# A change to a kernel

A Trainium2 kernel in raw Bass. Each change is traced through the code before it is run; then its result is given, and at the end why.

## The inputs

From the reference program:

~~~python
D_MODEL = 1024
BATCH = 1
SEQ = 256
DEPTH = 2
N_META = 16
GRID_W = 64
BLOCK = 128
FRONT_PAD = BLOCK - N_META
EPS = 1e-6
D_FF = 4 * D_MODEL
A_HEADS = 4
A_DK = 128
A_DV = 128
A_CHUNK = 64
A_CONV = 5
A_QKW = A_HEADS * A_DK
A_VW = A_HEADS * A_DV
B_HEADS = 8
B_KV = 2
B_HD = 64
B_WIN = 128
B_QW = B_HEADS * B_HD
B_KVW = B_KV * B_HD
C_HEADS = 8
C_KV = 2
C_HD = 128
C_QW = C_HEADS * C_HD
C_KVW = C_KV * C_HD
ROPE_THETA = 10000.0
MIX_AB = A_VW + B_QW
AB_SIZES = (A_QKW, A_QKW, A_VW, A_VW, 2 * A_HEADS, 2 * A_HEADS, B_QW, B_KVW, B_KVW)
IN_AB = sum(AB_SIZES)
IN_C = C_QW + 2 * C_KVW
N_MEM = 256
NEG_INF = -1e30
HEAD_DIM = 64
ROPE_DIM = HEAD_DIM // 4
ROPE_THETA_2 = 500000.0
A_HEADS_2 = 8
A_WIDTH = A_HEADS_2 * HEAD_DIM
MOBA_BLOCK = 256
MOBA_TOPK = 3
MOBA_QCHUNK = 32
B_GROUPS = 8
B_WIDTH = B_GROUPS * HEAD_DIM
GMLP_CHUNK = 128
GLA_HEADS = 4
GLA_DK = (D_MODEL // 2) // GLA_HEADS
GLA_DV = D_MODEL // GLA_HEADS
GLA_LOWRANK = 16
GLA_TAU = 16.0
GLA_CHUNK = 64
def setup_inputs(seed=0):
    out = dict(first_inputs(seed))
    for name, value in second_inputs(seed + 1).items():
        if name != "x":
            out[name + "_2"] = value
    return out
def setup_inputs(seed=0):
    import zlib
    import numpy as np
    out = dict(_drawn_inputs(seed))
    spreads = {}
    factors = {'attn_norm_g': 3.498,
     'a_out_norm_g': 5.881,
     'b_q_norm_g': 8.0,
     'b_k_norm_g': 8.0,
     'b_sink': 8.0,
     'c_q_norm_g': 8.0,
     'c_k_norm_g': 8.0,
     'norm_mix_2': 3.08,
     'norm_mem_q_2': 8.0,
     'norm_mem_kv_2': 8.0,
     'norm_ffn_2': 3.991,
     'ev_q_gain_2': 8.0,
     'ev_k_gain_2': 8.0,
     'ev_b_s_2': 8.0,
     'ev_ln_g_2': 8.0,
     'ev_ln_b_2': 8.0,
     'od_b_g_2': 8.0,
     'od_o_gain_2': 7.978,
     'xa_q_gain_2': 8.0,
     'xa_k_gain_2': 8.0}
    for name, (base, spread) in spreads.items():
        noise = np.random.default_rng([zlib.crc32(name.encode()), seed]).standard_normal(out[name].shape)
        drawn = base * np.exp(spread * noise) if base else spread * noise
        out[name] = jnp.asarray(drawn.astype(out[name].dtype))
    for name, factor in factors.items():
        out[name] = (out[name] * factor).astype(out[name].dtype)
    return out
~~~

## The kernel

This version passes the check below. Parts that the changes do not touch are left out, as marked.

~~~python
from contextlib import ExitStack
import numpy as np
import concourse.bass as bass
from concourse import mybir
F32, F32R, I32 = mybir.dt.float32, mybir.dt.float32r, mybir.dt.int32
ALU, ACT, AX = mybir.AluOpType, mybir.ActivationFunctionType, mybir.AxisListType
P = 128
D = 1024
KD = D // P
NMETA, SEQ, GRID_W = 16, 256, 64
T = NMETA + SEQ
REAL = slice(NMETA, T)
TILES = [(0, NMETA), (NMETA, NMETA + P), (NMETA + P, T)]
WINDOW = 128
BLOCK = 512
HALF = BLOCK // 2
# ... lines 17 to 21 left out
UNIT = BLOCK
# ... lines 23 to 26 left out
def shape_constants():
# ... lines 28 to 68 left out
    for m, (a, b) in enumerate(TILES):
# ... lines 70 to 72 left out
    def pack(named):
        at, place = 0, {}
        for name, table in named.items():
            place[name] = (at, table.shape[1])
            at += table.shape[1]
# ... lines 78 to 85 stand in the diff
        return (into, width, x[rows, c:c + width].rearrange("(k p) n -> p k n", p=P))
    def add(name, blocks, **more):
        nonlocal at
        phases[name] = Phase(at, blocks, **more)
        at += len(blocks)
    x = w["w_in_ab"][0]
    add("ab_qkvz", [[cols(x, c)] for c in range(0, 2048, BLOCK)])
    add("ab_qb", [[cols(x, 2064)]])
    add("ab_kvb", [[cols(x, 2576, 256), cols(x, 2048, 128, into=256)]])
    add("ab_out", [[cols(w["w_out_ab"][0], c)] for c in (0, BLOCK)])
    def relu_mlp(layer):
        up = w["w_ff1"][layer].rearrange("(k p) (g n) -> g p k n", p=P, n=UNIT)
        down = w["w_ff2"][layer].rearrange("(g k p) n -> g p k n", p=P, k=UNIT // P)
        blocks = [[(0, BLOCK, up[0])]]
        for i in range(N_UNITS):
            if i + 1 < N_UNITS:
                blocks.append([(0, BLOCK, up[i + 1])])
            blocks.append([(None, 0, down[i])])
        add(f"mlp{layer}", blocks, up=up, down=down)
# ... lines 105 to 119 stand in the diff
        add(f"x_out{layer}", [[cols(w["xa_w_out_2"][layer], c)] for c in (0, BLOCK)])
        gu, down = w["ffn_w_gu_2"][layer], w["ffn_w_down_2"][layer]
        blocks = []
        for c in range(0, D_FF2, HALF):
            blocks.append([cols(gu, c, HALF), cols(gu, D_FF2 + c, HALF, into=HALF)])
            if c % UNIT == 0 and c >= UNIT:
                blocks.append([(None, 0, down[c - UNIT:c].rearrange("(k p) n -> p k n", p=P))])
        blocks.append([(None, 0, down[D_FF2 // UNIT * UNIT:].rearrange("(k p) n -> p k n", p=P))])
        add(f"swiglu{layer}", blocks)
    for layer in range(2):
        second(layer)
    return phases, at
# ... lines 132 to 139 left out
def program(nc, w, out):
    phases, n_blocks = weight_plan(w)
    (_, C), (_, E) = shape_constants()
    (cw, ew) = (sum(n for _, n in C.values()), sum(n for _, n in E.values()))
    with ExitStack() as ctx:
        def sb(name, shape, dtype=F32):
            return ctx.enter_context(nc.sbuf_tensor(name, shape, dtype))
# ... lines 147 to 154 stand in the diff
        cst = sb("cst", [P, cw])
        early = sb("early", [P, 2048])
        gains = sb("gains", [P, 8 * len(NORMS)])
        late = sb("late", [P, N_LATE_ROWS])
        rs = sb("rs", [P, T])[:]
        rs_tok = sb("rs_tok", [P, 3])[:]
        rs_mem, rs_mem_tok = sb("rs_mem", [P, SEQ])[:], sb("rs_mem_tok", [P, 2])[:]
        squares, square_sum = sb("squares", [P, 2, T]), sb("square_sum", [P, T])
        work = sb("work", [P, 2656])
        att = sb("att", [P, 1856])
        mx = sb("mx", [P, 14304])
        small = sb("small", [P, 768])
        psum = [ctx.enter_context(nc.psum_tensor(f"ps{i}", [P, 512], F32)) for i in range(8)]
        tile_bank, b4, b5, b6, b7 = psum[:4], psum[4], psum[5], psum[6], psum[7]
        def area(tensor, at, *shape):
            n = int(np.prod(shape))
            ap = tensor[:, at:at + n]
# ... lines 172 to 176 left out
        def table(name):
            at, n = C[name]
            return cst[:, at:at + n]
        def early_table(name):
            at, n = E[name]
            return early[:, at:at + n]
        ident, ones, blk64, eps = table("ident"), table("ones"), table("blk64"), table("eps")
        memory = area(early, 0, KD, SEQ)
# ... lines 185 to 217 left out
        mq, mk, mv = area(mx, 4096, 4, SEQ), area(mx, 5120, 4, SEQ), area(mx, 6144, 2, BLOCK)
        gu, gv, gt = area(mx, 7168, 4, SEQ), area(mx, 8192, 2, BLOCK), area(mx, 9216, 2, BLOCK)
        ws_rows, ws_t = gt, area(mx, 10240, 8, P)
        ln_g, ln_b, b_s = area(mx, 11264, BLOCK), area(mx, 11776, BLOCK), area(mx, 12288, 4, P)
# ... lines 222 to 226 left out
        wg1, wg2 = area(small, 300, KD, 16), area(mx, 13312, BLOCK)
# ... lines 228 to 233 left out
        raw_in = [sem("raw_in0"), sem("raw_in1")]
        high_split, low_split = sem("high_split"), sem("low_split")
        tile_summed, tile_read = sem("tile_summed"), sem("tile_read")
# ... lines 237 to 248 left out
        dve_step, act_step, out_sent = sem("dve_step"), sem("act_step"), sem("out_sent")
        M = {n: sem(n) for n in (
            "conv_done d_copied d_cum d_cum_read d_diff d_dm d_egr d_first d_gate_exp d_gates d_gk d_kdec "
            "d_ks d_n d_nb d_o d_o_read d_r d_rows d_s d_s_read d_turned d_v d_vnew d_w d_w_copied d_x d_y "
# ... lines 253 to 279 stand in the diff
            n = x["chunks"].stop - x["chunks"].start
            return b7[x["parts"], 0:n * P].rearrange("p (c q) -> p c q", q=P)[:, :, 0:x["nq"]]
        def g_out(c):
# ... lines 283 to 315 left out
        def _(sp):
            sp.dma_start(x_rows, w["x"][0].rearrange("(m p) d -> p m d", p=P)).then_inc(x_in, 16)
            sp.dma_start(meta_rows[0:NMETA], w["meta_tokens"]).then_inc(x_in, 16)
# ... lines 319 to 325 stand in the diff
                    if wide[b]:
                        target = slot.rearrange("p (k two) n -> p k (two n)", two=2)[:, 0:chunks]
                    else:
                        target = slot[:, 0:chunks, into:into + width]
                    sp.dma_start(target, source).then_inc(raw_in[b % 2], 16)
            for name, ph in phases.items():
                if ph.up is not None:
                    load(ph.first, ph.blocks[0])
                    with sp.Fori(0, (N_UNITS - 2) // LOOP_UNITS) as g:
                        load(ph.first + 1, [(0, BLOCK, ph.up[2 * g + 1])], g)
                        load(ph.first + 2, [(None, 0, ph.down[2 * g])], g)
                        load(ph.first + 3, [(0, BLOCK, ph.up[2 * g + 2])], g)
                        load(ph.first + 4, [(None, 0, ph.down[2 * g + 1])], g)
                    for i in range(ph.n - 3, ph.n):
                        load(ph.first + i, ph.blocks[i])
                else:
                    for i, loads in enumerate(ph.blocks):
                        load(ph.first + i, loads)
# ... lines 344 to 364 stand in the diff
                if tile_at[b] + t >= 4:
                    pe.wait_ge(tile_read, looped(tile_at[b] + t - 3, LOOP_TILES, g))
            def block_t(b, x, ts, ready=None, norm=None, g=None):
# ... lines 368 to 387 stand in the diff
                        at_k = 4 * (unit % 2) + k
                        pe.matmul(tile_bank[t % 4][:, 0:n], hi[:, k, cols], a_hi[:, at_k, ts], start=k == 0, stop=False)
                        pe.matmul(tile_bank[t % 4][:, 0:n], hi[:, k, cols], a_lo[:, at_k, ts], start=False, stop=False)
                        mm = pe.matmul(tile_bank[t % 4][:, 0:n], lo[:, k, cols], a_hi[:, at_k, ts], start=False,
                                       stop=k == chunks - 1)
                    mm.then_inc(tile_summed, 1)
# ... lines 394 to 403 stand in the diff
                n = norms[0]
                norms[0] += 1
                pe.wait_ge(sum_added, 8 * (n + 1))
# ... lines 407 to 409 left out
            def norm_turn(source, starts):
# ... lines 411 to 413 left out
                for i, s in enumerate(starts):
# ... lines 415 to 433 left out
            def head_norms(units, swap=None):
                base, r0 = hn[0], ropes[0]
                for i, (tiles, n, matrix) in enumerate(units):
# ... lines 437 to 443 left out
            at = [0]
            def attention(units):
                base, split0, n = at[0], op[0], len(units)
                def scores(i):
# ... lines 448 to 450 left out
                    for c, (q, k) in enumerate(zip(x["q"], x["k"])):
# ... lines 452 to 454 left out
                def turn(i):
# ... lines 456 to 459 left out
                    for c, (rows, first, _) in enumerate(x["keys"]):
# ... lines 461 to 463 left out
                def values(i):
# ... lines 465 to 468 left out
                    for r in range(nv):
                        for c, (rows, _, vs) in enumerate(x["keys"]):
# ... lines 471 to 482 left out
                at[0] += n
# ... lines 484 to 488 left out
            def mlp_relu(name, ts):
                first, ready = phases[name].first, hidden_ready()
                base = op[0]
                block_t(first, u, ts, ready=ready, norm=ts)
# ... lines 493 to 502 left out
            def mlp_swiglu(name, ts):
                b, ready = phases[name].first, hidden_ready()
                base = op[0]
                for i in range(D_FF2 // HALF):
                    block_t(b, u, ts, ready=ready if i == 0 else None, norm=ts if i == 0 else None)
# ... lines 508 to 513 left out
            def hidden_ready():
                op[0] += KD
                return op[0] - KD
            def gated_delta():
                for i, (m, source) in enumerate(delta_turns()):
# ... lines 519 to 528 left out
                for c, (s, e) in enumerate(TILES):
# ... lines 530 to 537 left out
                for j, (c, d) in enumerate(BATCHES):
# ... lines 539 to 581 left out
                for j, (c, d, first, lastone) in enumerate(SCAN):
# ... lines 583 to 635 left out
            def linear_attention():
                pe.wait_ge(wg_in, 16)
                for i in range(2 * KD):
                    mm = pe.matmul(b4[0:16, 0:SEQ], wg1[:, i % KD], u[i // KD][:, i % KD, REAL].bitcast(F32),
                                   start=i == 0, stop=i == 2 * KD - 1)
# ... lines 641 to 682 left out
            def closing():
                pe.wait_ge(tile_read, tile_at[n_blocks])
                for m in range(2):
                    for k4 in range(2):
                        turn_rows(tile_bank, [(k * P, P, hidden[:, 4 * k4 + k, NMETA + m * P:NMETA + (m + 1) * P]) for k in range(4)])
# ... lines 688 to 690 left out
            def turn_rows(banks, jobs):
# ... lines 692 to 694 left out
                for lo, rows, source in jobs:
                    mm = pe.transpose(banks[n % len(banks)][:, lo:lo + rows], source, ident[0:rows, 0:rows])
                mm.then_inc(turned, 1)
                n_turn[0] += 1
            turn_rows(tile_bank, [(0, 96, gain_rows[0:96]), (P, N_LATE_ROWS, late_rows[0:N_LATE_ROWS])])
            pe.wait_ge(x_in, 32)
            for k in range(KD):
                ks = slice(k * P, (k + 1) * P)
                turn_rows(tile_bank, [(0, NMETA, meta_rows[0:NMETA, ks])]
# ... lines 704 to 706 left out
            block_t(first_of("ab_qkvz"), u, full, ready=hidden_ready(), norm=full)
            norm_turn(rs, [0, 16, 144])
            for i in range(1, 4):
                block_t(first_of("ab_qkvz") + i, u, slice(0, T))
            block_t(first_of("ab_qb"), u, slice(0, T))
# ... lines 712 to 726 stand in the diff
            pe.wait_ge(M["kv_dup"], 1)
            pe.wait_ge(tile_read, tile_at[b + 1])
            units = []
            for m, h in window_units():
                lo, hi = TILES[m]
                half = slice(64 * (h % 2), 64 * (h % 2) + 64)
                g = h // 4
                units.append(dict(
                    q=[qb[half, h // 2, lo:hi]], k=[kdup[half, g]], nq=hi - lo, nk=T, parts=half,
                    keys=[(e - s, s, [vb[0:e - s, c, 64 * g:64 * g + 64]]) for c, (s, e) in enumerate(TILES)]))
# ... lines 737 to 744 left out
            ready = hidden_ready()
            for i in range(2):
                block_t(first_of("c_q") + i, u, REAL, ready=ready if i == 0 else None, norm=full if i == 0 else None)
                if i == 0:
                    norm_turn(rs, [0, 16, 144])
            pe.wait_ge(mem_in, 16)
# ... lines 751 to 767 stand in the diff
            pe.wait_ge(rs_tok_ready, turns[0])
            head_norms([(1, SEQ, ones)] * 8 + [(1, T, ones)] * 2, table("swap_pairs"))
            pe.wait_ge(hn_roped, ropes[0])
            pe.wait_ge(tile_read, tile_at[b + 1])
            units = []
            for m in range(2):
                for h in range(8):
                    g = h // 4
                    units.append(dict(
                        q=[qc[:, h, m * P:m * P + P]], k=[kc[:, g]], nq=P, nk=T, parts=slice(0, P),
                        keys=[(e - s, s, [vc[0:e - s, c, g * P:g * P + P]]) for c, (s, e) in enumerate(TILES)]))
# ... lines 779 to 781 left out
            for layer in range(2):
                ready = hidden_ready()
                name = ("ev_in", "od_in")[layer]
                b = first_of(name)
                if layer == 0:
                    block_t(b, u, REAL, ready=ready, norm=REAL)
# ... lines 788 to 792 left out
                else:
                    block_t(b, u, REAL, ready=ready, norm=REAL)
# ... lines 795 to 800 left out
                op[0] += KD
                pe.wait_ge(operand_split, op[0])
                b = first_of(f"xkv{layer}")
# ... lines 804 to 807 left out
                if layer == 0:
# ... lines 809 to 811 left out
                    for m in range(2):
                        for h in range(8):
                            half = slice(64 * (h % 2), 64 * (h % 2) + 64)
                            units.append(dict(
# ... lines 816 to 825 left out
                out_product(f"mix_out{layer}", REAL)
                b = first_of(f"xq{layer}")
                block_t(b, u, REAL, ready=hidden_ready(), norm=REAL)
# ... lines 829 to 832 left out
                for m in range(2):
                    for h in range(4):
                        units.append(dict(
# ... lines 836 to 840 left out
                out_product(f"x_out{layer}", REAL)
                mlp_swiglu(f"swiglu{layer}", REAL)
            closing()
        @block.scalar
        def _(act):
            op, fin, step = [0], [0], [0]
            def link(ins):
# ... lines 848 to 868 stand in the diff
                f = fin[0]
                fin[0] += 1
                x = hidden[:, k, ts] if source is None else source
                act.wait_ge(*ready)
                act.activation(u_hi[:, k, ts], x, ACT.Copy, scale=gain(norm, k)).then_inc(operand_high, 1)
# ... lines 874 to 911 left out
            at = [0]
            def attention(units):
                base, n = at[0], len(units)
# ... lines 915 to 926 left out
                def copy(i):
# ... lines 928 to 933 left out
                    while c < len(rows):
# ... lines 935 to 937 left out
                        ins = act.activation(at_pt[0:rows[c], v % 2, c:e, 0:x["nq"]],
                                             b6[0:rows[c], c * P:e * P].rearrange("p (c q) -> p c q", q=P)[:, :, 0:x["nq"]],
                                             ACT.Copy)
                        c = e
                    ins.then_inc(at_copied, 1)
                def result(i):
                    x, v = units[i], base + i
                    act.wait_ge(at_summed, v + 1)
                    act.activation(attention_out(a_hi, x), attention_bank(x), ACT.Copy).then_inc(operand_high, 1)
# ... lines 947 to 955 left out
                at[0] += n
            def residual(name, norm, ts):
                def evac(i, t):
                    finish_chunk(4 * i + t, norm, (tile_read, tile_at[phases[name].first + i] + t + 1), ts)
                stream(name, evac)
            ff = [0]
            def mlp_relu(name, norm, ts):
                first, base, f0 = phases[name].first, op[0], ff[0]
                def up(b, unit, g=None):
# ... lines 965 to 975 stand in the diff
                    down(first + 2, g)
                    up(first + 3, 2, g)
                    down(first + 4, g)
                last = first + phases[name].n - 3
                up(last, N_UNITS - 1)
                down(last + 1)
                op[0] = base + D_FF // P
                ff[0] += D_FF // P
                closing_down(last + 2, norm, ts)
            def closing_down(b, norm, ts):
# ... lines 986 to 993 stand in the diff
                    for t in range(4):
                        if t < 2:
                            act.wait_ge(tile_read, tile_at[b] + t + 1)
                            act.activation(ff_s[:, t, 0:n], ff_z[:, t, 0:n], ACT.Silu).then_inc(silu_ready, 1)
                        else:
                            ff[0] += 1
                            act.wait_ge(ff_ready, ff[0])
# ... lines 1001 to 1020 stand in the diff
            norm_rs(rs, T)
            def conv(i, t):
                c = 4 * i + t
# ... lines 1024 to 1030 left out
            b = tile_at[phases["ab_qb"].first]
# ... lines 1032 to 1034 left out
            for g in range(2):
                for half in range(2):
                    ins = act.activation(kdup[64 * half:64 * half + 64, g], kb[64 * g:64 * g + 64], ACT.Copy)
# ... lines 1038 to 1050 left out
            for i, (m, source) in enumerate(delta_turns()):
                n = TILES[m][1] - TILES[m][0]
                act.wait_ge(M["d_turned"], i + 1)
                act.activation((v_tok if source == 8 else k_tok)[0:n, m], (b4, b5)[i % 2][0:n, 0:4 * P].rearrange(
                    "p (h d) -> p h d", h=4), ACT.Copy).then_inc(M["d_copied"], 1)
# ... lines 1056 to 1059 left out
            for j, (c, d) in enumerate(BATCHES):
# ... lines 1061 to 1065 left out
                for level in range(1, n_levels(n)):
                    y += 1
                    act.wait_ge(M["d_w"], y)
                    act.activation(wt[0:n, 0:4 * n], b7[0:n, 0:4 * n], ACT.Copy).then_inc(M["d_w_copied"], 1)
            act.wait_ge(tile_read, tile_at[phases["ab_qkvz"].first] + 16)
            act.activation(za, za, ACT.Silu).then_inc(M["silu_r"], 1)
            log_and_exp()
            def gated_norms(units, chunk_of):
                head_norms(units)
                for c in chunk_of:
                    gated[0] += 1
                    act.wait_ge(hn_gated, gated[0])
                    act.activation(a_hi[:, c, gts], hn_t[:, (gated[0] - 1) % 2, 0:gts.stop - gts.start], ACT.Copy)\
# ... lines 1079 to 1087 left out
            for k in range(KD):
# ... lines 1089 to 1093 left out
            stream("c_kv", nothing)
            norm_rs(rs_mem, SEQ)
            b = tile_at[phases["c_q"].first]
# ... lines 1097 to 1103 left out
            for layer in range(2):
                def memory_operand():
                    for k in range(KD):
                        act.activation(a_hi[:, k, 0:SEQ], memory[:, k], ACT.Copy, scale=gain(f"memkv{layer}", k))\
# ... lines 1108 to 1110 left out
                if layer == 0:
                    first = tile_at[phases["ev_in"].first]
                    def gelu(i, t):
# ... lines 1114 to 1116 left out
                        if i == 4:
                            act.wait_ge(tile_read, first + 4 * i + t + 1)
                            part = gv[:, t % 2, t // 2 * HALF:(t // 2 + 1) * HALF]
                            act.activation(part, part, ACT.Gelu).then_inc(M["gelu"], 1)
                    stream("ev_in", gelu, 0, 2)
                    memory_operand()
                    stream("ev_in", gelu, 2)
# ... lines 1124 to 1128 left out
                    head_norms([(x[:, i], SEQ, 1.0 / 64, SEQ, (tile_read, first + 4 * j + i + 1))
                                for j, x in enumerate((mq, mk)) for i in range(4)])
# ... lines 1131 to 1139 left out
                    for c in range(2):
                        act.wait_ge(M["g_read"], c + 1)
                        act.activation(a_hi[:, 4:8, 16 + c * P:16 + (c + 1) * P], g_out(c), ACT.Copy)\
                            .then_inc(operand_high, 1)
                        op[0] += 1
                else:
                    first = tile_at[phases["od_in"].first]
                    stream("od_in", nothing, 0, 2)
                    memory_operand()
                    stream("od_in", nothing, 2)
# ... lines 1150 to 1168 left out
                    for m in range(2):
                        act.wait_ge(M["l_kst"], m + 1)
                        act.activation(kst[:, m], (b4, b5)[m][:, 0:4 * P].rearrange("p (h d) -> p h d", h=4), ACT.Copy)\
# ... lines 1172 to 1175 left out
                residual(f"mix_out{layer}", f"memq{layer}", REAL)
                norm_rs(rs[:, REAL], SEQ)
                stream(f"xq{layer}", nothing)
                b, bk = tile_at[phases[f"xq{layer}"].first], tile_at[phases[f"xkv{layer}"].first]
# ... lines 1180 to 1183 left out
                residual(f"x_out{layer}", f"ffn{layer}", REAL)
                norm_rs(rs[:, REAL], SEQ)
                mlp_swiglu(f"swiglu{layer}", "mix1" if layer == 0 else None, REAL)
        @block.vector
        def _(dve):
            op, fin, step = [0], [0], [0]
            def link(ins):
# ... lines 1191 to 1210 stand in the diff
                dve.tensor_tensor(target, source, high.bitcast(F32), ALU.subtract).then_inc(operand_split, 1)
            def finish_low(k, norm, ts, source=None):
                op[0] += 1
                dve.wait_ge(operand_high, op[0])
                dve.scalar_tensor_tensor(u_lo[:, k, ts], hidden[:, k, ts], gain(norm, k),
                                         u_hi[:, k, ts].bitcast(F32), ALU.mult, ALU.subtract).then_inc(operand_split, 1)
# ... lines 1217 to 1225 left out
            def scaled(target, t, gt, ts, scale=None):
                dve.wait_ge(tile_summed, gt + 1)
                n = ts.stop - ts.start
                dve.tensor_tensor(target, tile_bank[t][:, 0:n], rs[:, ts] if scale is None else scale, ALU.mult)\
                    .then_inc(tile_read, 1)
            def scaled_tokens(target, t, gt, column):
                dve.wait_ge(tile_summed, gt + 1)
                dve.tensor_scalar(target, tile_bank[t][:, 0:HALF], column, None, ALU.mult).then_inc(tile_read, 1)
            def add_tile(k, t, gt, ts, first=False):
                dve.wait_ge(tile_summed, gt + 1)
                dve.wait_ge(tile_read, gt)
                dve.tensor_tensor(hidden[:, k, ts], tile_bank[t][:, 0:ts.stop - ts.start], hidden[:, k, ts], ALU.add)\
# ... lines 1238 to 1289 left out
            at = [0]
            biased = [0]
            def attention(units):
                base, n = at[0], len(units)
# ... lines 1294 to 1334 left out
                at[0] += n
            def residual(name, norm, ts):
                def evac(i, t, gt):
                    add_tile(4 * i + t, t, gt, ts)
                    if 4 * i + t >= 1:
                        finish_low(4 * i + t - 1, norm, ts)
                stream(name, evac)
                finish_low(KD - 1, norm, ts)
            ff = [0]
            def mlp_relu(name, norm, ts):
                first, base, f0 = phases[name].first, op[0], ff[0]
                def low(unit, t, g):
                    k = 4 * (unit % 2) + t
                    dve.wait_ge(operand_high, looped(base + 4 * unit + t + 1, 4 * LOOP_UNITS, g))
                    dve.tensor_tensor(a_lo[:, k, ts], ff_a[:, t % 2, ts], a_hi[:, k, ts].bitcast(F32), ALU.subtract)\
                        .then_inc(operand_split, 1)
                def up(b, unit, g=None):
                    for t in range(4):
                        gt, f = looped(tile_at[b] + t, LOOP_TILES, g), f0 + 4 * unit + t
                        if f >= 2:
                            dve.wait_ge(ff_ready, looped(f - 1, 4 * LOOP_UNITS, g))
                        scaled(ff_z[:, t % 2, ts], t, gt, ts)
                        if t >= 2:
                            low(unit, t - 2, g)
                        dve.wait_ge(operand_split, looped(base + 4 * unit + t - 1, 4 * LOOP_UNITS, g))
# ... lines 1360 to 1367 stand in the diff
                with dve.Fori(0, (N_UNITS - 2) // LOOP_UNITS) as g:
                    up(first + 1, 1, g)
                    down(first + 2, ts, g=g)
                    up(first + 3, 2, g)
                    down(first + 4, ts, g=g)
                last = first + phases[name].n - 3
                up(last, N_UNITS - 1)
                op[0] += D_FF // P
                ff[0] += D_FF // P
                down(last + 1, ts)
                down(last + 2, ts, norm)
            def down(b, ts, norm=None, g=None):
                for k in range(KD):
# ... lines 1381 to 1388 stand in the diff
            def mlp_swiglu(name, norm, ts):
                b, n = phases[name].first, ts.stop - ts.start
                for i in range(D_FF2 // HALF):
                    for t in range(4):
                        gt = tile_at[b] + t
# ... lines 1394 to 1398 left out
                        if t >= 2:
                            ff[0] += 1
                            dve.wait_ge(operand_split, op[0])
# ... lines 1402 to 1409 stand in the diff
                    b += 1
                    if i % 2 == 0 and i >= 2:
# ... lines 1412 to 1419 stand in the diff
            dve.tensor_scalar(col("b_q"), col("b_q"), 64.0 ** -0.5, None, ALU.mult)
            dve.tensor_scalar(col("c_q"), col("c_q"), 128.0 ** -0.5, None, ALU.mult)
            dve.tensor_scalar(col("ev_q"), col("ev_q"), 64.0 ** -0.5, None, ALU.mult)
# ... lines 1423 to 1425 left out
            for k in range(KD):
                dve.wait_ge(turned, k + 2)
                dve.tensor_copy(hidden[:, k], tile_bank[(k + 1) % 4][:, 0:T]).then_inc(turn_read, 1)
# ... lines 1429 to 1451 left out
            def project_kvb(i, t, gt):
                if t == 0:
                    scaled(kb, t, gt, full)
                if t == 1:
                    dve.wait_ge(tile_summed, gt + 1)
                    dve.tensor_tensor(vb, tile_bank[1][:, 0:3 * P].rearrange("p (m d) -> p m d", m=3),
                                      rs_tok.unsqueeze(2).to_broadcast([P, 3, P]), ALU.mult).then_inc(tile_read, 1)
                if t == 2:
                    dve.wait_ge(tile_summed, gt + 1)
                    dve.tensor_tensor(hab, tile_bank[2][:, 0:48].rearrange("p (m d) -> p m d", m=3),
# ... lines 1462 to 1483 left out
            for j, (c, d) in enumerate(BATCHES):
# ... lines 1485 to 1492 left out
                dve.tensor_tensor(d_tmp[0:n, c, dh], rows[0:n, :, last_row], gcc[0:n, c, dh], ALU.subtract)
                link(dve.tensor_tensor(dmn, rows[0:n], gcc[0:n, c, dh].unsqueeze(2).to_broadcast([n, 4, n]), ALU.subtract))
# ... lines 1495 to 1509 left out
                for level in range(n_levels(n)):
                    i = levels_before(j) + level
                    dve.wait_ge(M["d_y"], i + 1)
                    if level == 0:
                        dve.wait_ge(M["d_nb"], i + 1)
                        dve.tensor_tensor(heads(x[0:n]), eye, heads(nb_[0:n, 0:4 * n]), ALU.subtract)
                        dve.tensor_tensor(heads(xt[0:n, 0:4 * n]), eye, heads(b5[0:n, 0:4 * n]), ALU.subtract)\
# ... lines 1517 to 1519 left out
                    if level < n_levels(n) - 1:
                        dve.tensor_tensor(xt[0:n, 0:4 * n], xt[0:n, 0:4 * n], b6[0:n, 0:4 * n], ALU.subtract)
                    dve.tensor_tensor(x[0:n], x[0:n], b5[0:n, 0:4 * n], ALU.subtract).then_inc(M["d_x"], 1)
# ... lines 1523 to 1525 left out
            for j, (c, d, first, lastone) in enumerate(SCAN):
# ... lines 1527 to 1535 left out
                else:
# ... lines 1537 to 1539 left out
                    dve.tensor_tensor(r, v_tok[0:n, c], r, ALU.subtract).then_inc(M["d_r"], 1)
# ... lines 1541 to 1573 left out
            def closing(first_turn):
                for i in range(4):
                    dve.wait_ge(turned, first_turn + i + 1)
                    dve.tensor_copy(out_rows[:, i // 2, i % 2 * BLOCK:(i % 2 + 1) * BLOCK],
                                    tile_bank[(first_turn + i) % 4][:]).then_inc(turn_read, 1)
# ... lines 1579 to 1584 left out
            for k in range(KD):
                dve.wait_ge(turned, 10 + k)
                dve.tensor_copy(memory[:, k], (b4, b5)[(9 + k) % 2][:, 0:SEQ]).then_inc(turn_read, 1)
            def project_ckv(i, t, gt):
# ... lines 1589 to 1591 left out
                dve.wait_ge(tile_summed, gt + 1)
                if t == 2:
                    dve.tensor_tensor(vc[:, 1:3], tile_bank[2][:].rearrange("p (m d) -> p m d", m=2),
                                      rs_tok[:, 1:3].unsqueeze(2).to_broadcast([P, 2, HALF]), ALU.mult).then_inc(tile_read, 1)
                else:
                    dve.tensor_scalar(vc[:, 0], tile_bank[3][:, 0:HALF], rs_tok[:, 0:1], None, ALU.mult)\
                        .then_inc(tile_read, 1)
            stream("c_kv", project_ckv)
# ... lines 1600 to 1610 left out
            for layer in range(2):
                rms_ready()
                def memory_low():
                    for k in range(KD):
# ... lines 1615 to 1625 left out
                if layer == 0:
                    def project_ev(i, t, gt):
                        if i == 1 and t == 0:
                            turn_rs(rs_tok[:, 0:2], 2)
                        if i in (2, 4):
                            part = (mv, gv)[i // 4][:, t % 2, t // 2 * HALF:(t // 2 + 1) * HALF]
# ... lines 1632 to 1666 left out
                    wide = [P, 16, 64]
# ... lines 1668 to 1677 left out
                    dve.tensor_tensor(gv, gv, ln_b.unsqueeze(1).to_broadcast([P, 2, BLOCK]), ALU.add).then_inc(M["g_n"], 1)
# ... lines 1679 to 1686 left out
                else:
# ... lines 1688 to 1730 left out
                    for c in range(4):
# ... lines 1732 to 1734 left out
                        if c < 3:
                            dve.wait_ge(M["l_ds"], c + 1)
                            for half in range(2):
                                new = (b4, b5)[half][:].rearrange("p (h v) -> p h v", h=2)
                                part = l_state[:, 2 * half:2 * half + 2]
# ... lines 1740 to 1765 left out
        def _(pool):
            fin = [0]
            def rows(target, at, n, source):
                pool.dma_start(target[at:at + n], source).then_inc(rows_in, 16)
# ... lines 1770 to 1833 left out
            pool.wait_ge(turn_read, 1 + 2 * KD)
# ... lines 1835 to 1841 left out
            pool.wait_ge(turn_read, 1 + 2 * KD + 4)
# ... lines 1843 to 1862 left out
~~~

## The check

Each version is built for the chip and then run in the instruction-level simulator with its race detector on. The run must end, and the outputs must be finite and agree with the reference within bounds. A version can fail by a data race, a semaphore race, a deadlock, NaN or inf, wrong values, a read of memory that it has not written, or a refusal by the build. The simulator fills memory that was never written with NaN and refuses most reads of bytes that still belong to an earlier tile.

## Change 1, to the kernel above

~~~diff
--- before.py
+++ after.py
@@ -78,8 +78,9 @@
         return np.concatenate([np.asarray(t, np.float32) for t in named.values()], axis=1), place
     return pack(tables), pack(early)
 class Phase:
-    def __init__(self, first, blocks, up=None, down=None):
+    def __init__(self, first, blocks, up=None, down=None, token_blocks=(), done=None):
         self.first, self.blocks, self.n, self.up, self.down = first, blocks, len(blocks), up, down
+        self.token_blocks, self.done = token_blocks, done
 def weight_plan(w):
     phases, at = {}, 0
     def cols(x, c, width=BLOCK, rows=slice(None), into=0):
@@ -105,15 +106,15 @@
     relu_mlp(0)
     x = w["w_qkv_c"][0]
     add("c_q", [[cols(x, c)] for c in (0, BLOCK)])
-    add("c_kv", [[cols(x, 1024)]])
+    add("c_kv", [[cols(x, 1024)]], done=(1, 2, 4, 4))
     add("c_out", [[cols(w["w_out_c"][0], c)] for c in (0, BLOCK)])
     relu_mlp(1)
     def second(layer):
         if layer == 0:
-            add("ev_in", [[cols(w["ev_w_in_2"][0], c)] for c in range(0, 2560, BLOCK)])
+            add("ev_in", [[cols(w["ev_w_in_2"][0], c)] for c in range(0, 2560, BLOCK)], token_blocks=(2, 4))
         else:
-            add("od_in", [[cols(w["od_w_in_2"][0], c)] for c in range(0, 3072, BLOCK)])
-        add(f"xkv{layer}", [[cols(w["xa_w_kv_2"][layer], c)] for c in range(0, 2048, BLOCK)])
+            add("od_in", [[cols(w["od_w_in_2"][0], c)] for c in range(0, 3072, BLOCK)], token_blocks=(2, 3))
+        add(f"xkv{layer}", [[cols(w["xa_w_kv_2"][layer], c)] for c in range(0, 2048, BLOCK)], token_blocks=(2, 3))
         out = w["ev_w_out_2"][0] if layer == 0 else w["od_w_out_2"][0]
         add(f"mix_out{layer}", [[cols(out, c)] for c in (0, BLOCK)])
         add(f"xq{layer}", [[cols(w["xa_w_q_2"][layer], c)] for c in (0, BLOCK)])
@@ -147,8 +148,8 @@
         def sem(name):
             return ctx.enter_context(nc.semaphore(name))
         raw = sb("raw", [P, 2, KD, BLOCK])
-        w_hi = sb("w_hi", [P, 2, KD, HALF], F32R)
-        w_lo = sb("w_lo", [P, 2, KD, HALF], F32R)
+        w_hi = sb("w_hi", [P, 4, KD * P], F32R)
+        w_lo = sb("w_lo", [P, 4, KD * P], F32R)
         hidden = sb("hidden", [P, KD, T])
         u_hi, u_lo = sb("u_hi", [P, KD, T], F32R), sb("u_lo", [P, KD, T], F32R)
         a_hi, a_lo = sb("a_hi", [P, KD, T], F32R), sb("a_lo", [P, KD, T], F32R)
@@ -253,27 +254,26 @@
             "g_ln g_mixed g_n g_read g_sq g_stat gelu kv_dup l_att l_attc l_ds l_dsr l_e1 l_exp l_gate l_ks "
             "l_kst l_kstc l_low l_lowc l_o l_oc l_qk l_scan rope_angle rope_sin silu_done silu_r ws_read "
             "ws_turned ").split()}
-        landed_at, tile_at, wide, so_far = [], [0], [], [0, 0]
+        landed_at, tile_at, wide, quarter_done, so_far = [], [0], [], [], [0, 0]
         for ph in phases.values():
-            for loads in ph.blocks:
+            for i, loads in enumerate(ph.blocks):
                 so_far[len(landed_at) % 2] += 16 * len(loads)
                 landed_at.append(so_far[len(landed_at) % 2])
                 wide.append(loads[0][0] is None)
+                done = ph.done or ((2, 4, 6, 8) if wide[-1] else (2, 2, 4, 4) if i in ph.token_blocks else (1, 2, 3, 4))
+                quarter_done.append([tile_at[-1] + n for n in done])
                 tile_at.append(tile_at[-1] + (8 if wide[-1] else 4))
         LOOP_BLOCKS, LOOP_TILES, LOOP_LANDED, LOOP_UNITS = 4, 24, 32, 2
         def looped(count, per_iteration, g):
             return count if g is None else per_iteration * g + count
-        def half_done(b, half):
-            return tile_at[b] + (tile_at[b + 1] - tile_at[b]) // 2 * (half + 1)
-        def raw_half(b, half):
+        def raw_quarter(b, q):
             slot = raw[:, b % 2]
             if wide[b]:
                 slot = slot.rearrange("p (k two) n -> p k (two n)", two=2)
-            n = (2 if wide[b] else 1) * HALF
-            return slot[:, :, half * n:(half + 1) * n]
-        def split_half(part, b, half):
-            x = part[:, half]
-            return x.rearrange("p (k two) n -> p k (two n)", two=2) if wide[b] else x
+            n = (2 if wide[b] else 1) * P
+            return slot[:, :, q * n:(q + 1) * n]
+        def quarter(part, b, q):
+            return part[:, q].rearrange("p (k n) -> p k n", n=(2 if wide[b] else 1) * P)
         def attention_out(operand, x):
             return operand[x["parts"], x["chunks"], x["tokens"]]
         def attention_bank(x):
@@ -319,7 +319,7 @@
             sp.dma_start(cst[:], w["shape_tables"]).then_inc(cst_in, 16)
             def load(b, loads, g=None):
                 if b >= 2:
-                    sp.wait_ge(low_split, looped(2 * b - 2, 2 * LOOP_BLOCKS, g))
+                    sp.wait_ge(low_split, looped(4 * (b - 1), 4 * LOOP_BLOCKS, g))
                 for into, width, source in loads:
                     chunks = source.shape[1]
                     slot = raw[:, b % 2]
@@ -344,21 +344,22 @@
         @block.tensor
         def _(pe):
             op = [0]
-            def split_ready(b, half, g=None):
-                pe.wait_ge(low_split, looped(2 * b + half + 1, 2 * LOOP_BLOCKS, g))
-            def transposed_tile(half, lo, hi, x, ts, bank, ready=None):
+            def split_ready(b, q, g=None):
+                pe.wait_ge(low_split, looped(4 * b + q + 1, 4 * LOOP_BLOCKS, g))
+            def transposed_tile(q, x, ts, bank, ready=None):
                 n = ts.stop - ts.start
                 for k in range(KD):
                     if ready is not None:
                         pe.wait_ge(operand_split, ready + k + 1)
                     for i, (wx, ux) in enumerate(((w_hi, 0), (w_hi, 1), (w_lo, 0))):
-                        mm = pe.matmul(bank[:, 0:n], wx[:, half, k, lo:hi], x[ux][:, k, ts],
+                        mm = pe.matmul(bank[:, 0:n], wx[:, q, k * P:(k + 1) * P], x[ux][:, k, ts],
                                        start=k == 0 and i == 0, stop=k == KD - 1 and i == 2)
                 return mm
-            def token_tile(half, lo, hi, x, ts, bank, at):
+            def token_tile(q, n_quarters, n, x, ts, bank, at):
                 for k in range(KD):
                     for i, (ux, wx) in enumerate(((0, w_hi), (0, w_lo), (1, w_hi))):
-                        mm = pe.matmul(bank[:, at:at + hi - lo], x[ux][:, k, ts], wx[:, half, k, lo:hi],
+                        mm = pe.matmul(bank[:, at:at + n_quarters * n].rearrange("p (q n) -> p q n", n=n), x[ux][:, k, ts],
+                                       wx[:, q:q + n_quarters, k * P:k * P + n],
                                        start=k == 0 and i == 0, stop=k == KD - 1 and i == 2)
                 return mm
             def bank_free(b, t, g=None):
@@ -368,20 +369,18 @@
                 for t in range(4):
                     if t == 2 and norm is not None:
                         norm_sum(norm)
-                    if t % 2 == 0:
-                        split_ready(b, t // 2, g)
+                    split_ready(b, t, g)
                     bank_free(b, t, g)
-                    lo = t % 2 * P
-                    transposed_tile(t // 2, lo, lo + P, x, ts, tile_bank[t], ready if t == 0 else None)\
+                    transposed_tile(t, x, ts, tile_bank[t], ready if t == 0 else None)\
                         .then_inc(tile_summed, 1)
             def block_wide(b, unit, chunks, ts, ready, g=None):
                 n = ts.stop - ts.start
                 for t in range(8):
-                    if t % 4 == 0:
-                        split_ready(b, t // 4, g)
+                    if t % 2 == 0:
+                        split_ready(b, t // 2, g)
                     bank_free(b, t, g)
-                    half, cols = t // 4, slice(t % 4 * P, (t % 4 + 1) * P)
-                    hi, lo = split_half(w_hi, b, half), split_half(w_lo, b, half)
+                    cols = slice(t % 2 * P, (t % 2 + 1) * P)
+                    hi, lo = quarter(w_hi, b, t // 2), quarter(w_lo, b, t // 2)
                     for k in range(chunks):
                         if t == 0:
                             pe.wait_ge(operand_split, looped(ready + k + 1, 4 * LOOP_UNITS, g))
@@ -394,10 +393,10 @@
             def block_v(b, x, offset):
                 for t in range(4):
                     if t % 2 == 0:
-                        split_ready(b, t // 2)
+                        split_ready(b, t + 1)
                     bank_free(b, t)
                     a = offset + t % 2 * P
-                    token_tile(t // 2, 0, HALF, x, slice(a, a + P), tile_bank[t], 0).then_inc(tile_summed, 1)
+                    token_tile(t // 2 * 2, 2, P, x, slice(a, a + P), tile_bank[t], 0).then_inc(tile_summed, 1)
             u, a = (u_hi, u_lo), (a_hi, a_lo)
             norms = [0]
             def norm_sum(ts=slice(0, T)):
@@ -712,15 +711,16 @@
             b = first_of("ab_kvb")
             split_ready(b, 0)
             bank_free(b, 0)
-            transposed_tile(0, 0, P, u, slice(0, T), tile_bank[0]).then_inc(tile_summed, 1)
+            transposed_tile(0, u, slice(0, T), tile_bank[0]).then_inc(tile_summed, 1)
+            split_ready(b, 1)
             bank_free(b, 1)
             for m, s in enumerate((0, 16, 144)):
-                mm = token_tile(0, P, 2 * P, u, slice(s, s + P), tile_bank[1], m * P)
+                mm = token_tile(1, 1, P, u, slice(s, s + P), tile_bank[1], m * P)
             mm.then_inc(tile_summed, 1)
-            split_ready(b, 1)
+            split_ready(b, 2)
             bank_free(b, 2)
             for m, s in enumerate((0, 16, 144)):
-                mm = token_tile(1, 0, 16, u, slice(s, s + P), tile_bank[2], m * 16)
+                mm = token_tile(2, 1, 16, u, slice(s, s + P), tile_bank[2], m * 16)
             mm.then_inc(tile_summed, 2)
             head_norms([(1, T, blk64)] * 5)
             pe.wait_ge(hn_scaled, hn[0])
@@ -751,17 +751,17 @@
             for k in range(KD):
                 turn_rows((b4, b5), [(m * P, P, mem_rows[:, m, k * P:k * P + P]) for m in range(2)])
             b = first_of("c_kv")
-            split_ready(b, 0)
             for t in range(2):
+                split_ready(b, t)
                 bank_free(b, t)
-                transposed_tile(0, t * P, t * P + P, u, slice(0, T), tile_bank[t]).then_inc(tile_summed, 1)
-            split_ready(b, 1)
+                transposed_tile(t, u, slice(0, T), tile_bank[t]).then_inc(tile_summed, 1)
+            split_ready(b, 3)
             bank_free(b, 2)
             for m, s in enumerate((16, 144)):
-                mm = token_tile(1, 0, HALF, u, slice(s, s + P), tile_bank[2], m * HALF)
+                mm = token_tile(2, 2, P, u, slice(s, s + P), tile_bank[2], m * HALF)
             mm.then_inc(tile_summed, 1)
             bank_free(b, 3)
-            token_tile(1, 0, HALF, u, slice(0, P), tile_bank[3], 0).then_inc(tile_summed, 1)
+            token_tile(2, 2, P, u, slice(0, P), tile_bank[3], 0).then_inc(tile_summed, 1)
             norm_sum(slice(0, SEQ))
             norm_turn(rs_mem, [0, P])
             pe.wait_ge(turn_read, n_turn[0])
@@ -848,21 +848,20 @@
                 step[0] += 1
                 ins.then_inc(act_step, 1)
                 act.wait_ge(act_step, step[0])
-            def split_high(b, half, g=None):
+            def split_high(b, q, g=None):
                 if b >= n_blocks:
                     return
-                act.wait_ge(raw_in[b % 2], looped(landed_at[b], LOOP_LANDED, g))
+                if q == 0:
+                    act.wait_ge(raw_in[b % 2], looped(landed_at[b], LOOP_LANDED, g))
                 if b >= 1:
-                    act.wait_ge(tile_summed, looped(half_done(b - 1, half), LOOP_TILES, g))
-                act.activation(split_half(w_hi, b, half), raw_half(b, half), ACT.Copy).then_inc(high_split, 1)
+                    act.wait_ge(tile_summed, looped(quarter_done[b - 1][q], LOOP_TILES, g))
+                act.activation(quarter(w_hi, b, q), raw_quarter(b, q), ACT.Copy).then_inc(high_split, 1)
             def stream(name, evac, start=0, n=None):
                 ph = phases[name]
                 for i in range(start, ph.n if n is None else start + n):
-                    b = ph.first + i
-                    for half in range(2):
-                        evac(i, 2 * half)
-                        split_high(b + 1, half)
-                        evac(i, 2 * half + 1)
+                    for t in range(4):
+                        evac(i, t)
+                        split_high(ph.first + i + 1, t)
             def nothing(i, t):
                 pass
             def finish_chunk(k, norm, ready, ts, source=None):
@@ -965,11 +964,10 @@
                     for t in range(4):
                         act.wait_ge(ff_ready, looped(f0 + 4 * unit + t + 1, 4 * LOOP_UNITS, g))
                         act.activation(a_hi[:, 4 * (unit % 2) + t, ts], ff_a[:, t % 2, ts], ACT.Copy).then_inc(operand_high, 1)
-                        if t % 2 == 0:
-                            split_high(b + 1, t // 2, g)
+                        split_high(b + 1, t, g)
                 def down(b, g=None):
-                    for half in range(2):
-                        split_high(b + 1, half, g)
+                    for q in range(4):
+                        split_high(b + 1, q, g)
                 up(first, 0)
                 with act.Fori(0, (N_UNITS - 2) // LOOP_UNITS) as g:
                     up(first + 1, 1, g)
@@ -986,8 +984,8 @@
                 for k in range(KD):
                     if norm is not None:
                         finish_chunk(k, norm, (tile_read, tile_at[b] + k + 1), ts)
-                    if k % 4 == 2:
-                        split_high(b + 1, k // 4)
+                    if k % 2 == 1:
+                        split_high(b + 1, k // 2)
             def mlp_swiglu(name, norm, ts):
                 b, n = phases[name].first, ts.stop - ts.start
                 for i in range(D_FF2 // HALF):
@@ -1001,20 +999,19 @@
                             act.activation(a_hi[:, 2 * (i % 4) + t - 2, ts], ff_a[:, t - 2, 0:n], ACT.Copy)\
                                 .then_inc(operand_high, 1)
                             op[0] += 1
-                        if t % 2 == 0:
-                            split_high(b + 1, t // 2)
+                        split_high(b + 1, t)
                     b += 1
                     if i % 2 == 0 and i >= 2:
-                        for half in range(2):
-                            split_high(b + 1, half)
+                        for q in range(4):
+                            split_high(b + 1, q)
                         b += 1
                 log_and_exp()
                 closing_down(b, norm, ts)
             def log_and_exp():
                 nc.scalar.preload_act_table_set("natural_log_exp_and_others")
             log_and_exp()
-            split_high(0, 0)
-            split_high(0, 1)
+            for q in range(4):
+                split_high(0, q)
             act.wait_ge(cst_in, 16)
             for k in range(KD):
                 finish_chunk(k, "attn0", (turn_read, k + 2), slice(0, T))
@@ -1191,20 +1188,20 @@
                 step[0] += 1
                 ins.then_inc(dve_step, 1)
                 dve.wait_ge(dve_step, step[0])
-            def split_low(b, half, g=None):
+            def split_low(b, q, g=None):
+                b, q = (b, q) if q >= 0 else (b - 1, 3)
                 if b >= n_blocks:
                     return
-                dve.wait_ge(high_split, looped(2 * b + half + 1, 2 * LOOP_BLOCKS, g))
-                dve.tensor_tensor(split_half(w_lo, b, half), raw_half(b, half), split_half(w_hi, b, half).bitcast(F32),
-                                  ALU.subtract).then_inc(low_split, 1)
+                dve.wait_ge(high_split, looped(4 * b + q + 1, 4 * LOOP_BLOCKS, g))
+                dve.tensor_tensor(quarter(w_lo, b, q), raw_quarter(b, q), quarter(w_hi, b, q).bitcast(F32), ALU.subtract)\
+                    .then_inc(low_split, 1)
             def stream(name, evac, start=0, n=None):
                 ph = phases[name]
                 for i in range(start, ph.n if n is None else start + n):
                     b = ph.first + i
-                    for half in range(2):
-                        evac(i, 2 * half, tile_at[b] + 2 * half)
-                        split_low(b + 1, half)
-                        evac(i, 2 * half + 1, tile_at[b] + 2 * half + 1)
+                    for t in range(4):
+                        evac(i, t, tile_at[b] + t)
+                        split_low(b + 1, t - 1)
             def low_part(target, source, high):
                 op[0] += 1
                 dve.wait_ge(operand_high, op[0])
@@ -1360,8 +1357,7 @@
                         dve.wait_ge(tile_read, gt + 1)
                         dve.scalar_tensor_tensor(ff_a[:, t % 2, ts], ff_z[:, t % 2, ts], 0.0, ff_z[:, t % 2, ts],
                                                  ALU.max, ALU.mult).then_inc(ff_ready, 1)
-                        if t % 2 == 0:
-                            split_low(b + 1, t // 2, g)
+                        split_low(b + 1, t - 1, g)
                     low(unit, 2, g)
                     low(unit, 3, g)
                 up(first, 0)
@@ -1381,8 +1377,8 @@
                     add_tile(k, k % 4, looped(tile_at[b] + k, LOOP_TILES, g), ts)
                     if norm is not None and k >= 1:
                         finish_low(k - 1, norm, ts)
-                    if k % 4 == 3:
-                        split_low(b + 1, k // 4, g)
+                    if k % 2 == 1:
+                        split_low(b + 1, k // 2 - 1, g)
                 if norm is not None:
                     finish_low(KD - 1, norm, ts)
             ff_relu = 2 * D_FF // P
@@ -1402,8 +1398,7 @@
                             dve.wait_ge(tile_read, gt + 1)
                             dve.tensor_tensor(ff_a[:, t - 2, 0:n], ff_z[:, t - 2, 0:n], ff_s[:, t - 2, 0:n], ALU.mult)\
                                 .then_inc(ff_ready, 1)
-                        if t % 2 == 0:
-                            split_low(b + 1, t // 2)
+                        split_low(b + 1, t - 1)
                     for t in range(2):
                         k = 2 * (i % 4) + t
                         low_part(a_lo[:, k, ts], ff_a[:, t, 0:n], a_hi[:, k, ts])
@@ -1412,8 +1407,8 @@
                         down(b, ts)
                         b += 1
                 down(b, ts, norm)
-            split_low(0, 0)
-            split_low(0, 1)
+            for q in range(3):
+                split_low(0, q)
             dve.wait_ge(turned, 1)
             dve.tensor_copy(gains[:], tile_bank[0][:, 0:96])
             link(dve.tensor_copy(late[:], tile_bank[0][:, P:P + N_LATE_ROWS]))
~~~

### Trace

1. The diff, hunk by hunk.
- `Phase`: new `token_blocks` and `done`.
- `weight_plan`: `c_kv` gets `done=(1, 2, 4, 4)`; `ev_in` gets token blocks (2, 4); `od_in` and `xkv` get (2, 3).
- `w_hi`, `w_lo`: `[P, 2, KD, 256]` becomes `[P, 4, 1024]`, the same 16 KiB per partition.
- `quarter_done`, `raw_quarter` and `quarter` replace the half versions.
- SP `load`: `low_split` threshold `4 * (b - 1)`, 16 per trip.
- PE: `split_ready`, `transposed_tile`, `token_tile`, `block_t`, `block_wide`, `block_v` by quarters.
- PE `ab_kvb` and `c_kv`: quarter indices and waits.
- ACT: `split_high` by quarter in `stream`, both MLPs, `closing_down` and the start.
- DVE: `split_low` by quarter, with index -1 meaning quarter 3 of the previous block; the start splits three quarters.

2. Shapes. Narrow: `quarter` gives [P, 8, 128] and `raw_quarter` gives columns q\*128 to q\*128+128 of 8 chunks. They match. Wide: n=256, so `quarter` is [P, 4, 256] and the raw view [P, 4, 1024] is cut at q\*256. They match. Wide tile t reads quarter t//2, columns t%2\*128, chunk k<4, which is right. `token_tile(2, 2, P, ...)` writes a [P, 2, 128] view of 256 contiguous columns and moves `wx[:, 2:4, k*128:k*128+128]`, also [P, 2, 128]. Its partition step is one row and it stays within one bank. With n=16 the view is [P, 1, 16]. These operands close as legal.

3. Can SP overwrite raw early? `load(b)` waits for `4 * (b - 1)`, which is all four quarters of blocks 0 to b-2. Each low split follows its high split, so both readers of slot b%2 are done. In the loop, four blocks give 16 increments: `4 * LOOP_BLOCKS` is 16. Closed.

4. Loop counts. Take `mlp_relu`: blocks first+1 narrow, +2 wide, +3 narrow, +4 wide. The trip starts with (first+1, 3) still unsplit on DVE; `up` at t=0 calls `split_low(first+2, -1)`, that is (first+1, 3), waiting for `4b+4+16g`. `down(first+2)` at k=1 splits (first+2, 3), then k=3, 5, 7 split quarters 0, 1, 2 of first+3. `down(first+4)` ends with quarters 0 to 2 of first+5, leaving quarter 3 for the next trip. The order of increments stays 0, 1, 2, 3. After the loop, `up(last)` at t=0 picks up the leftover. At the last block `split_low(n_blocks, -1)` becomes (n_blocks-1, 3), remapped before the bound test, so it is issued. Closed.

5. Does the late quarter 3 deadlock PE? In `block_t`, tile 3 needs `low_split >= 4b+4`. DVE issues that after evacuating tile 0, which needs quarter 0 only. `norm_sum` stands before the t=2 wait and after tiles 0 and 1, whose quarters were split during the previous block. In `block_v`, t=0 needs quarter 1 and t=2 needs quarter 3; DVE gives the latter after tile 0. `c_kv` tile 2 waits for quarter 3 likewise. Wide tile 6 needs quarter 3, given after `add_tile` 1. None of these closes a cycle.

6. ACT against DVE. In `stream`, DVE at t waits for high quarter t-1 of b+1, which ACT issues after its `evac` t-1. In `up`, DVE has already given `ff_ready` for t before it waits for the high split of t-1. In `closing_down`, ACT's split 0 follows `finish_chunk(1)`, needing `tile_read` for tile 1; DVE asks for it at k=3. The swiglu has the same lag. For a token block `quarter_done` is (2, 2, 4, 4): ACT at t=0 waits for tile 1, which PE sums without ACT. Closed where printed; the unseen `evac` bodies are not judged.

7. Is each w_hi quarter free of all readers before ACT rewrites it? It has two readers: PE's matmuls and DVE's `tensor_tensor` in `split_low`. ACT waits only for `tile_summed >= quarter_done[b - 1][q]`. That covers DVE if PE waited for that quarter's `low_split` before the counted tile. In `block_t`, `block_wide`, `block_v` and `c_kv` it did: every quarter has a `split_ready` at or above its index.

8. `ab_kvb`, block b with S = tile_at[b], has `done` (1, 2, 3, 4). PE waits `split_ready(b, 0)`, `split_ready(b, 1)` and `split_ready(b, 2)`, at most `low_split >= 4b+3`. No PE line of this block waits for 4b+4, because quarter 3 holds no used columns. The third tile ends in `then_inc(tile_summed, 2)`, bringing the count to S+4. Its `bank_free(b, 2)` asks for `tile_read` S-1, a count reached in the previous block.

9. Where does DVE split (b, 3)? At t=0 of its `ab_kvb` stream, after `scaled(kb, ...)`. It reads `quarter(w_hi, b, 3)`, w_hi[:, 3]. The preceding split, (b, 2), is at t=3 of `ab_qb` and suffices for PE to run all three tile groups. So `tile_summed` can reach S+4 with DVE still evacuating tile 0.

10. What does ACT need for `split_high(b + 1, 3)`, which writes w_hi[:, 3]? `raw_in` at q=0 only: the load of b+1 waited for `low_split >= 4b`, block b-1. Then `tile_summed >= S+4`. Neither implies `low_split >= 4b+4`. Its own `high_split` is what DVE waits for, the wrong direction. Thus ACT's write for `ab_out` and DVE's read for `ab_kvb` quarter 3 are unordered. Before the change PE's `split_ready(b, 1)` covered the whole second half, including these columns, so the wait vanished with the finer split.

11. Could ACT's unseen evacuation of `ab_kvb` supply an order? Its stream call is in left-out lines. A wait on `tile_read` S+1 alone would not do, since that increment precedes the split. A wait on S+2 or later would not prove the split's completion by itself either: the Trainium skill's VectorE page says the drain between operations is a start-to-start gap, not a data-visibility fence. The printed waits contain no edge.

12. Other quarter-3 data: the raw columns 384 to 511 of `ab_kvb` hold an older block's weights, written and landed, so there is no NaN, and no result uses them.

13. Ranking: the unordered pair on w_hi[:, 3] between ACT's split for `ab_out` and DVE's split for `ab_kvb` is the only fault found, and it comes early, before the first output product. The values would probably be harmless, since that quarter's low part is unused, but the race detector judges order. Counts, shapes and deadlocks close elsewhere. The forecast is a data race, with the unseen ACT lines as the remaining doubt.

Verdict before the run: it fails with a data race (chance of passing: 14 in 100).

### Result

The version failed with a data race.

~~~text
RaceCondition: Single-core race (core 0)
WRITE(w_hi) without proper synchronization with prior op READ(w_hi) which is DVE instruction #130, but this WRITE is only synchronized with DVE instructions through #128.
Prior Instruction I-15913 : DVE TensorTensor wait:S[high_split]>=24 out=[dt.float32r@w_lo_set+3072:[[4096, 128], [1, 1024]]] in=[dt.float32@raw_set+4480:[[8192, 128], [512, 8], [1, 128]], dt.float32@w_hi_set+3072:[[4096, 128], [1, 1024]]] op=AluOpType.subtract  update:S[low_split]++1
Current Instruction I-12765 : ACT Activation wait:S[tile_summed]>=24 out=[dt.float32r@w_hi_set+3072:[[4096, 128], [1, 1024]]] in=[dt.float32@raw_set+384:[[8192, 128], [512, 8], [1, 128]], 0, 1, 0] func=ActivationFunctionType.Copy  update:S[high_split]++1
~~~

## Trying a fix

Step 10 found this fault. DVE's `high_split` >= 24 is block 5, `ab_kvb`, quarter 3; ACT's `tile_summed` >= 24 guards block 6, `ab_out`, same quarter. Making PE's last counted group wait for `low_split` >= 24 supplies the missing edge without changing any count.

~~~diff
--- before.py
+++ after.py
@@ -718,5 +718,5 @@
                 mm = token_tile(1, 1, P, u, slice(s, s + P), tile_bank[1], m * P)
             mm.then_inc(tile_summed, 1)
-            split_ready(b, 2)
+            split_ready(b, 3)
             bank_free(b, 2)
             for m, s in enumerate((0, 16, 144)):
~~~

PE's third tile group of `ab_kvb` now follows DVE's quarter 3 split, so its `tile_summed` increment orders ACT's later write behind that read. DVE issues the split after evacuating tile 0, which PE sums before the new wait, so no cycle forms. The other printed blocks already wait for every quarter. The main risk is a hidden race or deadlock involving evacuation bodies in left-out lines. Chance of passing: 86 in 100.

The patched version passed the check.

The run confirms that waiting for quarter 3 before the third tile group orders the pair and exposes no further race or deadlock in the simulator; the patched version was not run on a chip. It cures the fault and keeps the split by quarters, giving up only the third group's chance to start before quarter 3 is split. The doubt in the forecast about left-out evacuation bodies did not come true.

## Why change 1 failed

The rule comes from the code and the message: a count frees a buffer only for the readers that precede it. Where that count is the writer's only wait for the buffer's readers, the engine that raises it must itself have waited for every other reader, even for bytes it never uses; a wait by the writer on the other reader's own count would serve as well. Before the change `split_ready(b, 1)` covered the whole second half, columns 256 to 511.

On a chip the race could spoil only `w_lo` quarter 3 of block 5, which no matmul reads and block 6 rewrites. That follows from the code and was not run.

The trace in hindsight. Steps 7 to 10 decided the case and hold.

Step 11 is overdrawn where it says that a wait on a later `tile_read` "would not prove the split's completion". The VectorE page's warning concerns reading fresh writes, whereas the hazard here is an earlier read, and the message counts DVE instructions as a prefix ("through #128").

Step 11 also left open what ACT's left-out lines might supply. The result settles that doubt: nothing there ordered the pair, and the patched version passed with those lines untouched. Step 13's remark that the values would probably be harmless agrees with the code but was not run.

To carry over. When a split of a buffer is made finer, check for each piece, including one whose data nobody uses, that the engine which rewrites it is ordered behind every engine that reads it, either by its own wait or through the consumer whose count frees it.
